# A change to a kernel

A Trainium2 kernel in raw Bass. Each change is traced through the code before it is run; then its result is given, and at the end why.

## The inputs

From the reference program:

~~~python
D_MODEL = 2048
BATCH = 1
SEQ = 512
DEPTH = 1
DEC_BATCH = 8
DEC_SEQ = 16
PAST_LEN = 128
CHUNK = 64
N_PREV_CHUNKS = 8
BAND_PAST = N_PREV_CHUNKS * CHUNK
BAND = BAND_PAST + CHUNK
C_CONV = D_MODEL // 2
C_ATTN = D_MODEL - C_CONV
HEAD_DIM = 64
N_HEADS = C_ATTN // HEAD_DIM
CONV_WIDTH = 31
REL_CLIP = 256
N_KEYS = 128
N_EXPERTS = N_KEYS * N_KEYS
PEER_HEADS = 8
PEER_TOPK = 16
D_KEY = 256
D_HALF = D_KEY // 2
PEER_BLOCK = 128
N_IN = 2 * C_CONV + 3 * C_ATTN
EPS = 1e-6
kernel_name = 'hybrid_conv_bandattn_peer_stream_step'
_drawn_inputs = setup_inputs
def setup_inputs(seed: int = 0) -> dict:
    key = jax.random.key(seed)
    ks = jax.random.split(key, 24)
    f32 = jnp.float32
    def nrm(k, shape, s):
        return s * jax.random.normal(k, shape, f32)
    cache_len = min(BAND_PAST, PAST_LEN)
    return {
        'x_prompt': nrm(ks[0], (BATCH, SEQ, D_MODEL), 1.0),
        'x_sample': nrm(ks[1], (DEC_BATCH, DEC_SEQ, D_MODEL), 1.0),
        'c_prompt': nrm(ks[2], (BATCH, D_MODEL), 1.0),
        'c_sample': nrm(ks[3], (DEC_BATCH, D_MODEL), 1.0),
        'cache_conv': nrm(ks[4], (DEPTH, DEC_BATCH, CONV_WIDTH - 1, C_CONV), 0.5),
        'cache_attn_k': nrm(ks[5], (DEPTH, DEC_BATCH, cache_len, N_HEADS, HEAD_DIM), 1.0),
        'cache_attn_v': nrm(ks[6], (DEPTH, DEC_BATCH, cache_len, N_HEADS, HEAD_DIM), 1.0),
        'norm1_g': 1.0 + nrm(ks[7], (DEPTH, D_MODEL), 0.05),
        'norm2_g': 1.0 + nrm(ks[8], (DEPTH, D_MODEL), 0.05),
        'w_ada': nrm(ks[9], (DEPTH, D_MODEL, 6 * D_MODEL), 0.5 * D_MODEL ** -0.5),
        'b_ada': nrm(ks[10], (DEPTH, 6 * D_MODEL), 0.02),
        'w_in': nrm(ks[11], (DEPTH, D_MODEL, N_IN), D_MODEL ** -0.5),
        'w_dw': nrm(ks[12], (DEPTH, CONV_WIDTH, C_CONV), CONV_WIDTH ** -0.5),
        'b_dw': nrm(ks[13], (DEPTH, C_CONV), 0.02),
        'conv_ln_g': 1.0 + nrm(ks[14], (DEPTH, C_CONV), 0.05),
        'conv_ln_b': nrm(ks[15], (DEPTH, C_CONV), 0.02),
        'rel_bias_table': nrm(ks[16], (DEPTH, N_HEADS, 2 * REL_CLIP + 1), 0.3),
        'w_out': nrm(ks[17], (DEPTH, D_MODEL, D_MODEL), D_MODEL ** -0.5),
        'w_pq': nrm(ks[18], (DEPTH, D_MODEL, PEER_HEADS * D_KEY), D_MODEL ** -0.5),
        'sub_keys': nrm(ks[19], (DEPTH, 2, N_KEYS, D_HALF), D_HALF ** -0.5),
        'u_experts': nrm(ks[20], (DEPTH, N_EXPERTS, D_MODEL), D_MODEL ** -0.5),
        'v_experts': nrm(ks[21], (DEPTH, N_EXPERTS, D_MODEL), 0.5),
        'final_g': 1.0 + nrm(ks[22], (D_MODEL,), 0.05),
    }
def setup_inputs(seed=0):
    import zlib
    import numpy as np
    out = dict(_drawn_inputs(seed))
    spreads = {}
    factors = {'norm2_g': 2.868,
     'b_dw': 6.945,
     'conv_ln_g': 5.151,
     'conv_ln_b': 8.0,
     'rel_bias_table': 4.572}
    for name, (base, spread) in spreads.items():
        noise = np.random.default_rng([zlib.crc32(name.encode()), seed]).standard_normal(out[name].shape)
        drawn = base * np.exp(spread * noise) if base else spread * noise
        out[name] = __import__('jax').numpy.asarray(drawn.astype(out[name].dtype))
    for name, factor in factors.items():
        out[name] = (out[name] * factor).astype(out[name].dtype)
    return out
~~~

## The kernel

This version passes the check below. Parts that the changes do not touch are left out, as marked.

~~~python
import concourse.bass as bass
from concourse import mybir
from contextlib import ExitStack
def hybrid_encoder_step(nc, ins, outs):
    F32 = mybir.dt.float32
    U32 = mybir.dt.uint32
    ALU = mybir.AluOpType
    ACT = mybir.ActivationFunctionType
    AX = mybir.AxisListType
    P = 128
    D = 2048
    KT = D // P
# ... lines 13 to 15 left out
    TP = 4
    T = TP + 1
# ... lines 18 to 30 left out
    NRING = 4
# ... lines 32 to 37 left out
    TX = 2
    TY = T - TX
    NX, NY = TX * P, TY * P
    NPY = NP - NX
    PW = 512
    PAIR = 2 * P
    ctx = ExitStack()
    with ctx:
        def sem(name):
            return ctx.enter_context(nc.semaphore(name))
        R0 = ctx.enter_context(nc.sbuf_tensor("R0", [P, NRING * KT * BW], F32))
        RB = ctx.enter_context(nc.sbuf_tensor("RB", [P, 32880], F32))
        MS = ctx.enter_context(nc.sbuf_tensor("MS", [P, 3776], F32))
        PB = [ctx.enter_context(nc.psum_tensor(f"bank{i}", [P, 512], F32)) for i in range(8)]
        def rb(a, n, p=P):
            return RB[0:p, a:a + n]
# ... lines 54 to 57 left out
        ring = R0[:, :].rearrange("p (s k n) -> p s k n", s=NRING, k=KT)
# ... lines 59 to 64 left out
        modT = misc(32 * 16).rearrange("p (k c) -> p k c", c=16)
        A1T = misc(16 * 16).rearrange("p (k c) -> p k c", c=16)
        prmT = misc(64)
# ... lines 68 to 75 left out
        part = sm[:, 24:44].rearrange("p (t c) -> p t c", c=4)
        ssq, rs, tmpa = sm[:, 0:5], sm[:, 8:13], sm[:, 16:21]
        nmax = sm[:, 44:50].rearrange("p (b n) -> p b n", b=2)
        esum = sm[:, 52:58].rearrange("p (b n) -> p b n", b=2)
# ... lines 80 to 86 stand in the diff
        junk1 = rb(18432, D)
        ccx = rb(18432, 2 * CC, 120).rearrange("p (h n) -> p h n", h=2)
        xt = [rb(KB + t * D, D) if t < TX else rb(UB + (t - TX) * D, D) for t in range(T)]
        ext = rb(24576, EXT, NH)
        hTX = rb(0, KT * NX).rearrange("p (k n) -> p k n", k=KT)
        hTY = rb(HY, KT * NY).rearrange("p (k n) -> p k n", k=KT)
        UPW, USW = CTX + NP, CTX + NS
        uP = rb(UB, CT * UPW).rearrange("p (c n) -> p c n", c=CT)
        uS = rb(UB + CT * UPW, CT * NB * USW).rearrange("p (c b n) -> p c b n", c=CT, b=NB)
        conv_out = rb(KB, CT * NT).rearrange("p (c n) -> p c n", c=CT)
        kT = rb(KB, CT * NT).rearrange("p (c n) -> p c n", c=CT)
        catX = rb(CX, KT * NX).rearrange("p (k n) -> p k n", k=KT)
        catY = rb(CY, KT * NY).rearrange("p (k n) -> p k n", k=KT)
# ... lines 100 to 107 left out
        ost = rb(29696, 2048).rearrange("p (b n) -> p b n", b=2)
# ... lines 109 to 117 left out
        vP = rb(HY + 4736, 2 * T * P).rearrange("p (b t n) -> p b t n", b=2, t=T)
        kC = rb(UB, 1024).rearrange("p (s n) -> p s n", s=NB)
        vC = rb(UB + 1024, 2048).rearrange("p (b s n) -> p b s n", b=2, s=NB)
        kCT = rb(UB + 3072, 2048).rearrange("p (b s n) -> p b s n", b=2, s=NB)
        qX = rb(UB + 5120, 1024).rearrange("p (s n) -> p s n", s=NB)
        qXd = bass.AP(tensor=qX.tensor, offset=qX.offset, ap=[list(qX.ap)[0], [P + NS, NB], [1, NS]])
# ... lines 124 to 129 stand in the diff
        n2Y = B2Y[0]
        h2TX = rb(UB, KT * NX).rearrange("p (k n) -> p k n", k=KT)
        h2TY = rb(CY, KT * NY).rearrange("p (k n) -> p k n", k=KT)
        q2s = VS.rearrange("p (b n) -> p b n", b=2)
# ... lines 134 to 162 left out
        turned = [late(3 * P).rearrange("p (o t) -> p o t", o=3) for i in range(2)]
# ... lines 164 to 196 left out
        s_small, s_x, s_cc, s_ext = sem("small_in"), sem("x_in"), sem("conv_cache_in"), sem("ext_saved")
        s_bada = sem("b_ada_in")
        s_const, s_pool = sem("consts"), sem("pool_chain")
        s_silu, s_setT, s_setE = sem("cond_silu"), sem("setup_transposed"), sem("setup_copied")
        mod_done, mod_free, mod_saved = sem("mod_done"), sem("mod_free"), sem("mod_saved")
        s_modT, s_A1 = sem("mod_transposed"), sem("A1_ready")
        s_sq, s_v1, s_r1, s_xn = sem("sumsq"), sem("var_ready"), sem("sqrt_ready"), sem("xn_ready")
        xT_done, xT_act, xT_dve = sem("xT_done"), sem("xT_copied_act"), sem("xT_copied_dve")
# ... lines 205 to 226 left out
        o_done, o_free = sem("wout_done"), sem("wout_free")
        s_h2, s_h2T, s_h2E = sem("h2_ready"), sem("h2_T"), sem("h2_copied")
        q_done, q_read, s_s, s_se = sem("q2_done"), sem("q2_read"), sem("key_scores"), sem("key_scores_read")
# ... lines 230 to 243 left out
        s_x1t = [sem(f"x1_saved_{t}") for t in range(T)]
# ... lines 245 to 253 left out
        class Chain:
            def __init__(self, eng, s):
                self.eng, self.s, self.n, self.base = eng, s, 0, 0
            def mark(self, ins):
                ins.then_inc(self.s, 1)
                self.n += 1
            def sync(self):
                self.eng.wait_ge(self.s, self.base + self.n)
            def link(self, ins):
                self.mark(ins)
                self.sync()
# ... lines 265 to 282 left out
        def _(sp):
            def load(name, j, col):
                sp.dma_start(ring[:, j], wv[name][:, :, bass.ds(col, BW)]).then_inc(w_in_s[j], 16)
# ... lines 286 to 308 left out
            def load_x_half(m, name, slot, at):
                half = m % 2
                sp.dma_start(wide[:, slot], wv[name][:, half * 8:half * 8 + 8, at:at + PW]).then_inc(w_in_s[slot], 16)
# ... lines 312 to 345 left out
            def load_pq(m):
                sp.dma_start(ring[:, m % 2], wv["w_pq"][:, :, m * BW:(m + 1) * BW]).then_inc(w_q[m % 2], 16)
            for m in range(NPH):
# ... lines 349 to 352 left out
                else:
                    sp.wait_ge(q_done, 2 * m - 2)
# ... lines 355 to 359 left out
            def block_used(b):
# ... lines 361 to 366 left out
                else:
                    sp.wait_ge(q_done, 16 + 4 * (b - 9))
            def load_quarter(n, name, at):
# ... lines 370 to 375 left out
                sp.dma_start(quad[:, q], wv[name][:, 4 * q:4 * q + 4, at:at + PW]).then_inc(w_in_s[q], 16)
# ... lines 377 to 379 left out
            def values_out(j):
                for t in range(TY):
# ... lines 382 to 384 left out
                    sp.dma_start(dst[:, j * PW:(j + 1) * PW], vstY[v]).then_inc(s_vsty[v % 2], 16)
            for n in range(24):
                if n in (0, 2):
                    sp.wait_ge(q_done, 14 + n)
# ... lines 389 to 391 left out
                if 19 <= n < 22:
                    i = n - 15
                    sp.wait_ge(s_oE, i - 1)
                    sp.dma_start(kvo["k", 0][i - 2] if i < 6 else kvo["k", 1], ost[:, i % 2]).then_inc(s_osty[i % 2], 16)
# ... lines 396 to 427 left out
            for t in range(TX, TP):
                sp.dma_start(x1[t], xp[t]).then_inc(s_x5, 16)
            sp.dma_start(x1[TP], xs).then_inc(s_x5, 16)
            spread(g1Y, 2, s_g1)
            spread(A2Y, 4, s_sc2)
            sp.dma_start(n2Y, rows(ins["norm2_g"].tensor, [[0, P]], D)).then_inc(s_n2, 16)
# ... lines 434 to 438 left out
            def x1_out(j, cols):
                for t in range(TX, T):
                    sp.wait_ge(o_free, 4 + 8 + 3 * j + t - TX + 1)
                    sp.dma_start(x1_d[t][:, cols], x1[t][:, cols]).then_inc(s_x1t[t], 16)
# ... lines 443 to 447 left out
            for t in range(TX, T):
                sp.wait_ge(s_h2, t + 1)
                sp.dma_start(h2_d[t], x1[t]).then_inc(s_h2s, 16)
            for b in range(11, 14):
                load_block(b, "w_pq", (b - 10) * PW)
            sp.wait_ge(q_done, 32)
# ... lines 454 to 462 left out
            def finals():
                sp.dma_start(g2b, rows(mod_d, [[0, P]], D, 5 * D)).then_inc(s_fin, 16)
                sp.dma_start(fgb, rows(ins["final_g"].tensor, [[0, P]], D)).then_inc(s_fin, 16)
# ... lines 466 to 497 left out
            sp.wait_ge(s_yst, 16 * T)
        @block.gpsimd
        def _(pool):
            ch = Chain(pool, s_pool)
            dma = pool.dma_start
            dma(cnd[0:1, :], ins["c_prompt"]).then_inc(s_small, 16)
            dma(cnd[1:NCND, :], ins["c_sample"]).then_inc(s_small, 16)
# ... lines 505 to 510 stand in the diff
            dma(mrow, rows(ins["b_ada"].tensor, [[0, NCND]], 2 * D)).then_inc(s_bada, 16)
            dma(mrow2, rows(ins["b_ada"].tensor, [[0, NCND]], 4 * D, 2 * D)).then_inc(s_bada, 16)
            ch.link(pool.memset(ident, 0.0))
            pool.affine_select(out=ident, in_=ident, compare_op=ALU.not_equal, fill=1.0, base=0,
# ... lines 515 to 517 left out
            ch.link(pool.memset(blockmask, 0.0))
            ch.link(pool.affine_select(out=bm, in_=bm, compare_op=ALU.is_ge, fill=FAR, base=0,
# ... lines 520 to 522 left out
            for t in range(TP):
                dma(xt[t], xp[t]).then_inc(s_x, 16)
            dma(xt[TP], xs).then_inc(s_x, 16)
            dma(outs["new_conv_sample"].rearrange("l b k c -> (l b) k c")[:, 0:CTX - NS, :],
                ins["cache_conv"].rearrange("l b k c -> (l b) k c")[:, NS:CTX, :]).then_inc(s_cso, 16)
            pool.wait_ge(s_sq, 5)
            ccv = ins["cache_conv"].rearrange("l (h b) k c -> (l h) (b k) c", h=2)
            for h in range(2):
                dma(ccx[:, h], ccv[h]).then_inc(s_cc, 16)
            pool.wait_ge(s_setE, 2)
            dma(ext_d[:, 0, :], ext).then_inc(s_ext, 16)
            pool.wait_ge(mod_free, 4 + NM)
            dma(mod_d[:, 2 * D:], mrow2).then_inc(mod_saved, 16)
            pool.wait_ge(s_ext, 16)
            dma(ext_d[:, 1:, :], ext_d[:, 0:1, :].to_broadcast([NH, P - 1, EXT])).then_inc(s_ext, 16)
            for v in range(2 * TX):
                j, t = divmod(v, TX)
                pool.wait_ge(z_free, 2 + 16 + v + 1)
                dma(kvo["v", 0][t][:, j * PW:(j + 1) * PW], vst[v]).then_inc(s_vst[v], 16)
            def rows_stored(i):
                if i < 2:
                    pool.wait_ge(s_oE, i + 1)
                if i == 0:
                    dma(outs["new_conv_prompt"].rearrange("l o k c -> (l o k) c"), ost[0:CTX, 0]).then_inc(s_ost[0], 16)
                elif i == 1:
                    for b in range(NB):
                        dma(outs["new_conv_sample"].rearrange("l b k c -> (l b) k c")[b, CTX - NS:, :],
                            ost[NS * b:NS * b + NS, 1]).then_inc(s_ost[1], 16)
                else:
                    dma(kvo["k", 0][i - 2], ost[:, i % 2]).then_inc(s_ost[i % 2], 16)
# ... lines 553 to 556 left out
            def first_values(hp):
# ... lines 558 to 560 left out
                dma(vPX[:, pb], kvo["v", 0].rearrange("t p n -> p t n")[:, 0:TX, cs]).then_inc(s_vx[pb], 16)
            for hp in range(NH // 2):
# ... lines 563 to 565 left out
                if hp == 1:
# ... lines 567 to 569 left out
                    dma(g1X, rows(mod_d, [[0, P]], D, 2 * D)).then_inc(s_g1x, 16)
                    dma(A2X, rows(mod_d, [[0, P]], D, 4 * D)).then_inc(s_sc2x, 16)
                    dma(B2X, rows(mod_d, [[0, P]], D, 3 * D)).then_inc(s_sh2x, 16)
                    dma(n2X, rows(ins["norm2_g"].tensor, [[0, P]], D)).then_inc(s_n2x, 16)
            pool.wait_ge(pv_done, NH)
            for t in range(TX):
                dma(x1[t], xp[t]).then_inc(s_x5x, 16)
# ... lines 577 to 583 left out
            for j, cols in ((2, slice(0, 3 * PW)), (3, slice(3 * PW, D))):
                for t in range(TX):
                    pool.wait_ge(o_free, 4 + 2 * j + t + 1)
                    dma(x1_d[t][:, cols], x1[t][:, cols]).then_inc(s_x1t[t], 16)
            pool.wait_ge(s_h2E, 4 * TX)
            pool.iota(iota_u, pattern=[[1, TOPK]], base=0, channel_multiplier=0).then_inc(s_iota, 1)
            def gather(dst, table, T_, c, signal):
                pool.sem_inc(pool_passed, 1)
                pool.indirect_dma_start(dst, None, table,
                                        bass.IndirectOffsetOnAxis(ap=expert[T_ % 2][:, c:c + 1], axis=0)).then_inc(signal, 16)
# ... lines 594 to 607 left out
            pool.wait_ge(s_h2, TX)
# ... lines 609 to 633 left out
            for i in range(2):
                pool.wait_ge(s_vsty[i], 16 * 3)
        @block.tensor
        def _(pe):
# ... lines 638 to 645 stand in the diff
            for h in range(2):
                t = tr(PB[6][:, h * P:(h + 1) * P], skn[:, h], P)
            t.then_inc(s_setT, 1)
            pe.wait_ge(s_silu, 1)
            for k in range(KT):
                t = tr(PB[7][:, 9 * k:9 * k + 9], cnd[:, k * P:(k + 1) * P], NCND)
            t.then_inc(s_setT, 1)
            pe.wait_ge(s_setE, 6)
            def modulate(n, b, slot):
                pe.wait_ge(mod_free, n + 1)
                for k in range(KT):
                    g = k % 4
                    m = pe.matmul(PB[4 + b][32 * g:32 * g + NCND, 0:BW], cT[:, k, :],
                                  ring[:, slot, k, :], start=(k < 4), stop=(k >= KT - 4))
                m.then_inc(mod_done, 1)
            def turn_mods(m):
# ... lines 662 to 664 left out
                t.then_inc(s_modT, 1)
            def turn_x(g0, g1):
                pe.wait_ge(s_xn, T)
                for g in range(g0, g1):
                    if g >= 3:
                        pe.wait_ge(xT_act, g - 2)
                    for i in range(4):
                        src = xt[i][:, g * P:(g + 1) * P] if g < KT else xt[TP][:, (4 * (g - KT) + i) * P:][:, 0:P]
                        t = tr(PB[g % 3][:, i * P:(i + 1) * P], src, P)
                    t.then_inc(xT_done, 1)
            def turn_conv_cache():
                pe.wait_ge(s_cc, 32)
                pe.wait_ge(xT_act, KT + 4)
                for c2 in range(4):
                    if c2 == 3:
                        pe.wait_ge(cc_E, 1)
                    for i in range(4):
                        c, h = 2 * c2 + i // 2, i % 2
                        t = tr(PB[c2 % 3][:, i * 120:(i + 1) * 120], ccx[:, h, c * P:(c + 1) * P], 120)
                    t.then_inc(cc_T, 1)
            for n in range(NM1):
                pe.wait_ge(w_in_s[n % 4], 16 * (n // 4 + 1))
                for i in range(2):
                    k = 2 * (n % 8) + i
                    for m in range(4):
                        mm = pe.matmul(PB[4 + n // 8][32 * m:32 * m + NCND, :], cT[:, k, :],
                                       tall[:, n % 4, i, m * PW:(m + 1) * PW], start=(k == 0), stop=(k == KT - 1))
                mm.then_inc(mod_done, 1)
                if 7 <= n < 12:
                    turn_x(4 * (n - 7), 4 * (n - 6))
                if n == 12:
                    turn_conv_cache()
                    for m in range(4, 8):
# ... lines 698 to 705 stand in the diff
                    w = weights[:, k]
                    for i, src in enumerate(srcs):
                        m = pe.matmul(PB[2 * par + i][:, 0:src.shape[-1]], w, src[:, k],
                                      start=(k == 0), stop=(k == KT - 1))
                m.then_inc(signal, 1)
            pe.wait_ge(cc_E, 4)
            def glu_and_modulation(i, first):
                for b in range(2):
                    pe.wait_ge(w_in_s[b], i * 16 + 16 * 5)
                    for c in range(2):
                        pe.wait_ge(z_free, i * 4 + (2 * b + c + 1))
                        project((hTX, hTY), ring[:, b, :, c * P:(c + 1) * P], c, z_done, first and b == c == 0)
# ... lines 718 to 746 left out
            def channel_sum(bank, src, wait, used):
                for c in range(CT):
# ... lines 749 to 751 left out
                    m = pe.matmul(PB[bank + 1][:, 0:P], mean_w, src(c)[:, NP:NT], start=(c == 0), stop=(c == CT - 1))
# ... lines 753 to 762 left out
            for m in range(2):
                for half in range(2):
                    first_rows(m, half)
            first_rows(2, 0)
# ... lines 767 to 776 stand in the diff
            first_rows(4, 1)
            pe.wait_ge(s_tE, 4)
            channel_sum(6, lambda c: ysq[:, c % 2], s_ysq, s_ysq_used)
            first_rows(5, 0)
            first_rows(5, 1)
            pe.wait_ge(s_lnv, 1)
            for u in range(4):
                j, t = divmod(u, TX)
                pe.wait_ge(z_free, 2 + 24 + u + 1)
                turn_rows(4 + u, ost[:, t, j * PW:(j + 1) * PW], 4 + u)
            def rows_out(i):
                if i >= 1:
                    pe.wait_ge(s_oE, i if i == 1 else i - 2)
                for c in range(CT):
                    src = (uL[:, c] if i == 0 else uC[:, c] if i == 1
# ... lines 792 to 806 left out
            def first_turn(h):
# ... lines 808 to 813 left out
                tr(PB[2 + b][:, 2 * P:3 * P], sPX[:, b, 1, 128:256], P).then_inc(pt_ready, 1)
# ... lines 815 to 834 left out
            def turn_h2(t, x):
                pe.wait_ge(s_h2, t + 1)
                for q in range(4):
                    for i in range(4):
                        k = 4 * q + i
                        m = tr(PB[4 * (t % 2) + q][:, i * P:(i + 1) * P], x[:, k * P:(k + 1) * P], P)
                    m.then_inc(s_h2T, 1)
# ... lines 842 to 850 left out
            def key_queries(G, src, tiles):
                for n in range(16):
                    m, c = divmod(n, 2)
                    if c == 0:
# ... lines 855 to 861 stand in the diff
                        if n == 1:
                            key_scores(G, 1, tiles)
                key_scores(G, 15, tiles)
            pe.wait_ge(s_cat, CT)
            pe.wait_ge(pv_read, NH)
            for j in range(4):
                for half in range(2):
                    weights_in(half)
                    for t in range(TX):
                        v = TX * j + t
                        if half == 0:
                            pe.wait_ge(o_free, v + 1)
                        m = half_rows(catX, half, half, t, v % 4)
                        if half:
                            m.then_inc(o_done, 1)
                        elif t == TX - 1:
                            m.then_inc(w_used, 1)
# ... lines 879 to 886 stand in the diff
            def quarter_columns(src, q, c, bank):
                for i in range(4):
                    m = pe.matmul(PB[bank][:, 0:NY], quad[:, q, i, c * P:(c + 1) * P], src[:, 4 * q + i],
                                  start=(q + i == 0), stop=(q + i == 6))
                return m
            def quarter_rows(src, q, t, bank):
                for i in range(4):
                    m = pe.matmul(PB[bank][:, :], src[:, 4 * q + i, t * P:(t + 1) * P], quad[:, q, i, :],
# ... lines 895 to 946 left out
            def turn_weights(h):
# ... lines 948 to 958 left out
                tr(PB[5][:, 0:P], sS[:, b, P:2 * P], P).then_inc(pt_ready, 1)
# ... lines 960 to 987 left out
            for j in range(4):
                for q in range(4):
                    weights_in(q)
                    for t in range(TY):
                        v = j * TY + t
                        if q == 0 and v >= 6:
                            pe.wait_ge(o_free, 4 + 8 + v - 5)
# ... lines 995 to 999 left out
            pe.wait_ge(o_free, 4 + 8 + 12)
            for t in range(TX, T):
                if t == TX + 1:
                    pe.wait_ge(s_sq, 2 * T)
                if t == TX + 2:
                    pe.wait_ge(s_h2E, 4 * (TX + 1))
                turn_h2(t, x1[t])
            pe.wait_ge(s_h2E, 4 * T)
            for b in range(4):
                for q in range(4):
                    weights_in(q)
                    for c in range(4):
# ... lines 1012 to 1015 left out
                        if q == 3:
                            m.then_inc(q_done, 1)
# ... lines 1018 to 1043 left out
            def dense(pair):
                pe.wait_ge(w_read, 64 * (pair + 1))
                for i in range(NKEY):
                    slot, landed = v_slot(pair, i)
                    pe.wait_ge(v_piece[slot], landed)
                    for h in range(2):
                        for q in range(4):
                            x = pe.matmul(PB[4 * h + q][:, :], W[:, i, h * P:(h + 1) * P],
                                          vring[slot][:, q * PW:(q + 1) * PW], start=(i == 0), stop=(i == NKEY - 1))
# ... lines 1053 to 1056 left out
                for t in (2 * pair, 2 * pair + 1):
                    turn_picks(t)
                for t in (2 * pair, 2 * pair + 1):
                    scatter_tokens(t)
                dense(pair)
# ... lines 1062 to 1068 stand in the diff
                if t >= 1:
                    act.wait_ge(s_sq, t)
                A(junk1, xt[t], ACT.Square, accum_out=ssq[:, t:t + 1]).then_inc(s_sq, 1)
            act.wait_ge(s_v1, 1)
            A(rs, tmpa, ACT.Sqrt).then_inc(s_r1, 1)
            act.wait_ge(s_setE, 6)
            for g in range(KT + 4):
                act.wait_ge(xT_done, g + 1)
                if g < KT:
                    A(hTX[:, g], PB[g % 3][:, 0:NX], ACT.Copy)
                    A(hTY[:, g, 0:NPY], PB[g % 3][:, NX:NP], ACT.Copy).then_inc(xT_act, 1)
                else:
                    A(hTY[:, 4 * (g - KT):4 * (g - KT) + 4, NPY:NY], PB[g % 3][:, :].rearrange("p (k n) -> p k n", k=4),
                      ACT.Copy).then_inc(xT_act, 1)
            act.wait_ge(s_A1, 1)
            act.wait_ge(xT_act, KT + 4)
            for k in range(KT):
                A(hTX[:, k], hTX[:, k], ACT.Identity, scale=A1T[:, k, 0:1], bias=modT[:, k, 0:1]).then_inc(xT_act, 1)
            act.sem_inc(z_free, 2)
            for n in range(16):
# ... lines 1089 to 1091 left out
                if kind == 0:
                    A(uP[:, c, CTX:CTX + NX], pa[:, 0:NX], ACT.Copy)
                    A(uP[:, c, CTX + NX:], pb[:, 0:NPY], ACT.Copy)
                    A(uS[:, c, :, CTX:], pb[:, NPY:NY].rearrange("p (b s) -> p b s", s=NS), ACT.Copy).then_inc(z_free, 1)
                else:
                    if c >= 2:
                        act.wait_ge(s_u, c - 1)
                    A(sig[:, c % 2, 0:NX], pa[:, 0:NX], ACT.Sigmoid)
                    A(sig[:, c % 2, NX:NT], pb[:, 0:NY], ACT.Sigmoid).then_inc(z_free, 1)
            def keep_columns(n, dst, scale=1.0):
                act.wait_ge(z_done, n + 1)
                A(dst, PB[n % 4][:, 0:dst.shape[-1]], ACT.Copy, scale=scale).then_inc(z_free, 1)
            def turned_rows(u, dst):
                t = u % 2
                act.wait_ge(s_tT, u + 1)
                A(dst[:, :, t * P:(t + 1) * P], PB[6 + t if u < 4 else u][:, :].rearrange("p (c n) -> p c n", c=4),
                  ACT.Copy).then_inc(s_tE, 1)
            act.wait_ge(s_u, 8)
            for v in range(4):
                keep_columns(16 + v, vst[v])
            act.wait_ge(mod_saved, 16)
# ... lines 1113 to 1118 stand in the diff
                        act.wait_ge(s_tT, t + 1)
                    keep_columns(20 + 2 * j + t, qst[:, t], -DH ** -0.5)
                for t in range(TX):
                    turned_rows(2 * j + t, catX[:, CT + 4 * j:CT + 4 * j + 4])
# ... lines 1123 to 1125 left out
            for c in range(CT):
                act.wait_ge(s_xc, c + 1)
                if c >= 2:
                    act.wait_ge(s_ysq_used, c - 1)
                A(ysq[:, c % 2], conv_out[:, c], ACT.Square).then_inc(s_ysq, 1)
            for t in range(TX):
# ... lines 1132 to 1144 stand in the diff
            def keep_rows(i):
                n = CTX if i == 0 else P
                act.wait_ge(s_oT, i + 1 if i < 2 else i - 1)
                if i < 2:
                    act.wait_ge(s_ost[i], 16)
                elif i == 6:
# ... lines 1151 to 1153 left out
                A(ost[0:n, i % 2, 0:512], PB[6][0:n, :], ACT.Copy)
                A(ost[0:n, i % 2, 512:1024], PB[7][0:n, :], ACT.Copy).then_inc(s_oE, 1)
            act.wait_ge(s_uc, 1)
            def first_exp(h):
# ... lines 1158 to 1160 left out
                A(sPX[:, b, 1], sPX[:, b, 1], ACT.Exp, scale=-1.0, bias=nmax[:, b, 1:2], accum_out=esum[:, b, 1:2]).then_inc(ex_ready, 1)
            def first_copy(h):
# ... lines 1163 to 1166 left out
                A(pTX[:, b], PB[2 + b][:, 0:384], ACT.Copy).then_inc(pt_read, 1)
            def first_out(h):
# ... lines 1169 to 1171 left out
                A(catX[r, CT + hp], PB[4 + b][r, 0:NX], ACT.Copy).then_inc(pv_read, 1)
# ... lines 1173 to 1181 left out
            def row_squares(t, x, ready):
                act.wait_ge(o_free, ready)
                for c in range(4):
                    if t >= 1:
                        act.wait_ge(s_sq, T + t)
                    m = A(PB[4 + c][:, :], x[:, c * 512:(c + 1) * 512], ACT.Square, accum_out=part[:, t, c:c + 1])
                m.then_inc(s_sq, 1)
                act.wait_ge(s_v1, t + 2)
                A(rs[:, t:t + 1], tmpa[:, t:t + 1], ACT.Sqrt).then_inc(s_r1, 1)
            def keep_h2T(t, dst, at):
                for q in range(4):
                    act.wait_ge(s_h2T, 4 * t + q + 1)
                    A(dst[:, 4 * q:4 * q + 4, at * P:(at + 1) * P],
                      PB[4 * (t % 2) + q][:, :].rearrange("p (k n) -> p k n", k=4), ACT.Copy).then_inc(s_h2E, 1)
            def keep_scores(G, n, dst, tiles):
                b = n % 2
                act.wait_ge(s_s, 16 * G + n + 1)
                A(dst[:, 0:tiles, n], PB[4 + 2 * b][:, 0:tiles * P].rearrange("p (t n) -> p t n", t=tiles), ACT.Copy).then_inc(s_se, 1)
            def keep_queries(G, dst, tiles):
                for n in range(16):
                    act.wait_ge(q_done, 16 * G + n + 1)
                    if n >= 2:
                        act.wait_ge(s_s, 16 * G + n - 1)
                    bank = PB[n % 4 if G else 2 * (n % 2)]
                    A(q2s[:, n % 2, 0:tiles * P], bank[:, 0:tiles * P], ACT.Copy).then_inc(q_read, 1)
# ... lines 1207 to 1216 stand in the diff
            for c in range(CT):
                keep_columns(36 + c, kT[:, c, NX:NT])
            for i in range(4, 7):
                keep_rows(i)
            for i in range(4):
                act.wait_ge(s_vst[i], 16)
            for v in range(2 * TY):
                act.wait_ge(z_done, 44 + v + 1)
                A(vstY[v], PB[v][:, :], ACT.Copy).then_inc(z_free, 1)
            def copy_pT(h):
                act.wait_ge(pt_ready, NH + h + 1)
                act.wait_ge(pv_done, NH + h)
                A(pT[:, 0:512], PB[3][:, :], ACT.Copy)
                A(pT[:, 512:1024], PB[4][:, :], ACT.Copy)
                A(pT[:, 1024:1152], PB[5][:, 0:P], ACT.Copy).then_inc(pt_read, 1)
            def head_out(h):
# ... lines 1233 to 1236 left out
                A(catY[r, CT + hp, NPY:NY], PB[7][r, 0:P], ACT.Copy).then_inc(pv_read, 1)
            def head_weights(h):
# ... lines 1239 to 1244 left out
                A(sS[:, b], sS[:, b], ACT.Copy, scale=esum[:, b, 2:3]).then_inc(p_ready, 1)
            for h in range(-1, NH + 2):
                if h % 2 == 1 and h + 1 < NH:
# ... lines 1248 to 1257 left out
                    A(kCT[:, hp % 2, 4:8, :], PB[4][:, :].rearrange("p (s n) -> p s n", s=4), ACT.Copy).then_inc(kct_E, 1)
                if 0 <= h < NH:
# ... lines 1260 to 1264 left out
                    A(sS[:, b], sS[:, b], ACT.Exp, scale=-1.0, bias=nmax[:, b, 2:3], accum_out=esum[:, b, 2:3]).then_inc(ex_ready, 1)
# ... lines 1266 to 1284 left out
            def copy_turned(t):
                act.wait_ge(tr_done, t + 1)
                A(turned[t % 2], PB[4 + t % 2][:, 0:3 * P].rearrange("p (o t) -> p o t", o=3), ACT.Copy).then_inc(tr_read, 1)
# ... lines 1288 to 1292 left out
            def second_rows(n):
                act.wait_ge(oh_abs, rows_made(n, ACT_ROWS))
                A(oneh[n % 4][:, 1], oneh[n % 4][:, 1], ACT.Relu, scale=-1.0, bias=ones).then_inc(oh_act, 1)
            def keep_W(t):
# ... lines 1297 to 1305 left out
                for n in range(n0, n1):
                    at = (t % 2) * P + 4 * (n - n0)
                    act.wait_ge(oh_used, n + 1)
                    A(W[:, :, at:at + 4], PB[n % 4][:, :].rearrange("p (t i) -> p i t", t=4), ACT.Copy).then_inc(w_read, 1)
# ... lines 1310 to 1319 left out
            def row_sqrt(n, at, w):
                act.wait_ge(f_v, n + 1)
                A(fin[:, at + 2 * w:at + 3 * w], fin[:, at + w:at + 2 * w], ACT.Sqrt).then_inc(f_r, 1)
            def last_squares(n, x, junk, at):
                act.wait_ge(f_x, n + 1)
                A(junk, x, ACT.Square, accum_out=fin[:, at:at + 1]).then_inc(s_sq, 1)
# ... lines 1326 to 1355 left out
        def _(dve):
            ch = Chain(dve, s_dve)
            V = nc.vector
            STT, TT, TS, CP = V.scalar_tensor_tensor, V.tensor_tensor, V.tensor_scalar, V.tensor_copy
            def refine(r, v, t):
                ch.link(TT(t, r, r, ALU.mult))
                ch.link(TT(t, t, v, ALU.mult))
                ch.link(TS(t, t, -0.5, 1.5, ALU.mult, ALU.add))
# ... lines 1364 to 1375 stand in the diff
            CP(cT, PB[7][:, 0:9 * KT].rearrange("p (k c) -> p k c", c=9)).then_inc(s_setE, 1)
            dve.wait_ge(s_setE, 6)
            dve.wait_ge(s_bada, 32)
            def modulated(n, m, b):
                dve.wait_ge(mod_done, n + 1)
                for g in range(4):
                    t = TT(m, PB[4 + b][32 * g:32 * g + NCND, 0:BW], m, ALU.add)
                    if g < 3:
                        ch.link(t)
                t.then_inc(mod_free, 1)
            def first_block(m):
                dve.wait_ge(mod_done, 16 if m < 4 else 8)
                row, g = mrow[:, m * PW:(m + 1) * PW], m % 4
                TT(row, PB[5 if m < 4 else 4][32 * g:32 * g + NCND, :], row, ALU.add).then_inc(mod_free, 2)
            dve.wait_ge(s_sq, T)
            ch.link(TS(tmpa, ssq, 1.0 / D, EPS, ALU.mult, ALU.add))
            dve.sem_inc(s_v1, 1)
            dve.wait_ge(s_r1, 1)
            ch.link(V.reciprocal(rs, rs))
            ch.link(refine(rs, tmpa, ssq))
            for t in range(T):
                TS(xt[t], xt[t], rs[:, t:t + 1], None, ALU.mult).then_inc(s_xn, 1)
# ... lines 1398 to 1406 left out
            dve.wait_ge(s_modT, 8)
            ch.link(CP(modT[:, :, 0:9], PB[3][:, :].rearrange("p (k c) -> p k c", c=16)[:, :, 0:9]))
            STT(out=A1T[:, :, 0:9], in0=modT[:, KT:, 0:9], scalar=1.0,
                in1=prmT[:, 0:KT].unsqueeze(2).to_broadcast([P, KT, 9]), op0=ALU.add, op1=ALU.mult).then_inc(s_A1, 1)
            dve.wait_ge(s_A1, 1)
            dve.wait_ge(xT_act, KT + 4)
            for k in range(KT):
# ... lines 1414 to 1417 left out
                TT(o, o, modT[:, k, 1:9].unsqueeze(2).to_broadcast([P, NB, NS]), ALU.add).then_inc(xT_dve, 1)
# ... lines 1419 to 1421 left out
            def gated(c):
                dve.wait_ge(z_free, 2 + c // 2 * 4 + 2 + c % 2 + 1)
                TT(uP[:, c, CTX:], uP[:, c, CTX:], sig[:, c % 2, 0:NP], ALU.mult)
                TT(uS[:, c, :, CTX:], uS[:, c, :, CTX:], sig[:, c % 2, NP:NT].rearrange("p (b s) -> p b s", s=NS),
                   ALU.mult).then_inc(s_u, 1)
            def conv(c):
# ... lines 1428 to 1434 left out
                for k in range(WID):
# ... lines 1436 to 1440 left out
                    else:
# ... lines 1442 to 1448 left out
                        ch.mark(STT(out=oS, in0=iS, scalar=w, in1=oS, op0=ALU.mult, op1=ALU.add))
# ... lines 1450 to 1457 left out
                    conv(2 * i - 1)
                two_blocks(8 * i + 6)
                gated(2 * i + 1)
            conv(6)
# ... lines 1462 to 1467 stand in the diff
                TT(conv_out[:, c, NP:NT], conv_out[:, c, NP:NT], PB[5][:, 0:P], ALU.subtract).then_inc(s_xc, 1)
            dve.wait_ge(s_ysq_used, CT)
            v, r = ysq[:, 0], ysq[:, 1]
            ch.mark(TS(v[:, 0:NP], PB[6][:, :], EPS, None, ALU.add))
            ch.link(TS(v[:, NP:NT], PB[7][:, 0:P], EPS, None, ALU.add))
            dve.sem_inc(s_lnv, 1)
            dve.wait_ge(s_lnr, 1)
            ch.link(V.reciprocal(r, r))
            ch.link(refine(r, v, lnt))
            for c in range(CT):
                TT(conv_out[:, c], conv_out[:, c], r, ALU.mult).then_inc(s_lnx, 1)
# ... lines 1479 to 1483 left out
            def first_max(h):
# ... lines 1485 to 1490 left out
                TTR(sPX[:, b, 1], PB[b][:, 0:256], biasPX[:, h % 4], 1.0, 3e38, ALU.add, ALU.min, nmax[:, b, 1:2]).then_inc(mx_ready, 1)
            def first_norm(h):
                b = h % 2
                dve.wait_ge(ex_ready, h + 1)
                ch.link(V.reciprocal(esum[:, b, 0:2], esum[:, b, 0:2]))
                TS(sPX[:, b, 0, 128:256], sPX[:, b, 0, 128:256], esum[:, b, 0:1], None, ALU.mult)
                TS(sPX[:, b, 1], sPX[:, b, 1], esum[:, b, 1:2], None, ALU.mult).then_inc(p_ready, 1)
# ... lines 1498 to 1502 left out
                    first_max(h + 1)
                first_norm(h)
            def residual(v, j, x, g):
                dve.wait_ge(o_done, v + 1)
# ... lines 1507 to 1514 stand in the diff
                ch.link(TS(v, q, 1.0 / D, EPS, ALU.mult, ALU.add))
                dve.sem_inc(s_v1, 1)
# ... lines 1517 to 1522 stand in the diff
            dve.wait_ge(s_x5x, 16 * TX)
            dve.wait_ge(s_g1x, 16)
            for i in range(4):
                dve.wait_ge(s_vst[i], 16)
            for v in range(4 * TX):
                j, t = divmod(v, TX)
                residual(v, j, x1[t], g1X)
                if v == 3:
                    dve.wait_ge(s_sc2x, 16)
# ... lines 1532 to 1540 stand in the diff
                dve.sem_inc(dve_passed, 1)
            def choose(g, k):
                t, h = divmod(g, NPH)
                at = slice(h * TOPK, (h + 1) * TOPK)
                here = t < TX or (t == TX and h < HEADS)
# ... lines 1546 to 1554 left out
                if k == 0:
# ... lines 1556 to 1559 left out
                    dve.sem_inc(dve_passed, 1)
# ... lines 1561 to 1574 left out
                elif k == 5:
                    if h == NPH - 1 and t >= 2:
                        dve.sem_inc(S_free, 1)
# ... lines 1578 to 1594 left out
                elif k == 12:
                    if h == NPH - 1:
                        dve.sem_inc(sub_rdy, 1)
# ... lines 1598 to 1611 left out
                else:
                    CP(expert[t % 2][:, at], tef).then_inc(idx_rdy, 1)
            def weigh_picks(t, k):
# ... lines 1615 to 1624 left out
                else:
                    dve.wait_ge(gel_rdy, t + 1)
                    TT(w, w, dots[t % 2], ALU.mult).then_inc(w_rdy, 1)
# ... lines 1628 to 1640 left out
            def row_scale(n, at, w):
                ch.link(TS(fin[:, at + w:at + 2 * w], fin[:, at:at + w], 1.0 / D, EPS, ALU.mult, ALU.add))
                dve.sem_inc(f_v, 1)
# ... lines 1644 to 1646 left out
            def row_out(x, at):
                STT(out=x, in0=x, scalar=fin[:, at:at + 1], in1=fgb, op0=ALU.mult, op1=ALU.mult).then_inc(s_y, 1)
            def drain():
                dve.wait_ge(vp_used, NKEY)
                for h in range(2):
                    for q in range(4):
                        CP(kept[h][:, q * PW:(q + 1) * PW], PB[4 * h + q][:, :]).then_inc(acc_read, 1)
# ... lines 1654 to 1668 left out
            def last_rows():
# ... lines 1670 to 1672 left out
                TT(x1r[2], x1r[2], acc, ALU.add).then_inc(f_x, 1)
                dve.wait_ge(vp_used, NKEY * 2)
                dve.wait_ge(s_x1l, 32)
                for h in range(2):
# ... lines 1677 to 1680 left out
                    TT(x1r[h], x1r[h], accd[h], ALU.add).then_inc(f_x, 1)
                dve.wait_ge(s_sq, 2 * T + 1)
                row_scale(1, 10, 1)
                row_out(x1r[2], 13)
                dve.wait_ge(s_sq, 2 * T + 3)
# ... lines 1686 to 1691 left out
            def step(n):
                g, s = divmod(n, TOPK)
                t, h = divmod(g, NPH)
                if n == TX * P:
                    dve.wait_ge(s_h2, TX + 1)
# ... lines 1697 to 1732 left out
            dve.wait_ge(s_h2E, 4 * TX)
# ... lines 1734 to 1762 left out
            def pair_queries(hp):
                CP(qXd, catY[:, CT + hp, NPY:NY].rearrange("p (b s) -> p b s", s=NS)).then_inc(s_qx, 1)
# ... lines 1765 to 1783 left out
            for v in range(4 * TY):
# ... lines 1785 to 1788 left out
                TT(x[:, at], x[:, at], wtmp[:, v % 2], ALU.add).then_inc(o_free, 1)
                if v == 1:
                    dve.wait_ge(s_sc2, 16 * (1 + NB))
                    dve.wait_ge(s_n2, 16)
                    for b in range(2):
                        STT(out=A2Y[b], in0=A2Y[b], scalar=1.0, in1=n2Y, op0=ALU.add, op1=ALU.mult).then_inc(s_A2, 1)
# ... lines 1795 to 1809 left out
            for p in range(NPH * TOPK):
                dve.wait_ge(pick_in[p % NPICK], 16 * (p // NPICK + 1 + (NG * TOPK // NU if p % NPICK < NU else 0)))
                if p == 0:
                    dve.wait_ge(w_rdy, T)
                else:
                    dve.wait_ge(v_used, p)
                STT(out=acc, in0=pick_rows[p % NPICK], scalar=weight[TP][:, p:p + 1], in1=acc,
                    op0=ALU.mult, op1=ALU.add).then_inc(v_used, 1)
# ... lines 1818 to 1827 left out
def kernel(**inputs):
# ... lines 1829 to 1833 left out
    arrays, ins, outs = {}, {}, {}
    for name in _INS:
        a = _np.ascontiguousarray(inputs[name])
        arrays[f"in_{name}"] = a
        ins[name] = nc.dram_tensor(f"in_{name}", a.shape, _mybir.dt.from_np(a.dtype), kind="ExternalInput").ap()
    for name, shape in _OUTS:
        outs[name] = nc.dram_tensor(f"out_{name}", shape, _mybir.dt.float32, kind="ExternalOutput").ap()
# ... lines 1841 to 1843 left out
~~~

## The check

Each version is built for the chip and then run in the instruction-level simulator with its race detector on. The run must end, and the outputs must be finite and agree with the reference within bounds. A version can fail by a data race, a semaphore race, a deadlock, NaN or inf, wrong values, a read of memory that it has not written, or a refusal by the build. The simulator fills memory that was never written with NaN and refuses most reads of bytes that still belong to an earlier tile. The race detector takes semaphore waits and drains, with what follows from them, as order. Queue order serves between TensorE's matmuls and transposes, except in the row-tile case below; on another engine it does not order a compute instruction's write after an earlier compute instruction's read, whatever the distance. It also counts as data races, when nothing orders them, two engines on one PSUM bank and 32-partition quadrant, reads included; two matmuls from different row tiles of one tiling mode into one bank and quadrant; and two Pool instructions in which different Q7 cores both read or both write the same 16 partitions, the cores being counted from each operand's start partition. A wait on an engine's compute instruction covers its earlier compute instructions. Most reads of SBUF or PSUM bytes last written under another tensor's name are refused, padding included.

## Change 1, to the kernel above

~~~diff
--- before.py
+++ after.py
@@ -80,7 +80,7 @@
         HY, CX, CY, KB, UB = 4096, 10240, 14336, 20480, 25600
         mrow = RB[32:32 + NCND, CX:CX + 2 * D]
         cnd = rb(4096, D, NCND)
-        prm = rb(6144, P, 40)
+        prm = rb(6144, P, 56)
         wdw = rb(6272, CC, WID)
         skn = rb(7296, 2 * P).rearrange("p (h n) -> p h n", h=2)
         mrow2 = rb(CX, 4 * D, NCND)
@@ -124,6 +124,10 @@
         x1 = [rb(t * D, D) if t < TX else rb(HY + (t - TX) * D, D) for t in range(T)]
         otmp = VS[:, 0:2 * PW].rearrange("p (b n) -> p b n", b=2)
         g1X, A2X, B2X, n2X = (R0[:, 8192 + i * D:8192 + (i + 1) * D] for i in range(4))
+        xnX = [n2X, g1X]
+        B2T = modT[:, 0]
+        sc2T = modT[:, 1]
+        A2T = modT[:, 2]
         g1Y = [rb(KB + i * D, D) for i in range(2)]
         A2Y = [rb(KB + (2 + i) * D, D) for i in range(2)]
         B2Y = [rb(KB + 4 * D, D), rb(KB, D)]
@@ -505,6 +509,7 @@
             dma(prm[0:16, :], ins["norm1_g"].rearrange("l (k p) -> (l k) p", p=P)).then_inc(s_small, 16)
             for i, n in enumerate(("b_dw", "conv_ln_g", "conv_ln_b")):
                 dma(prm[16 + 8 * i:24 + 8 * i, :], ins[n].rearrange("l (k p) -> (l k) p", p=P)).then_inc(s_small, 16)
+            dma(prm[40:56, :], ins["norm2_g"].rearrange("l (k p) -> (l k) p", p=P)).then_inc(s_small, 16)
             dma(wdw, ins["w_dw"].rearrange("l k c -> (l k) c")).then_inc(s_small, 16)
             dma(skn, ins["sub_keys"].rearrange("l h n d -> n (l h) d")).then_inc(s_small, 16)
             dma(ext[:, 255:EXT - 1], ins["rel_bias_table"].rearrange("l h n -> (l h) n")[:, 0:384]).then_inc(s_small, 16)
@@ -638,8 +643,8 @@
             def tr(out, in_, k):
                 return pe.transpose(out, in_, ident[0:k, 0:k])
             pe.wait_ge(s_const, 1)
-            pe.wait_ge(s_small, 16 * 9)
-            tr(PB[4][:, 0:40], prm, 40).then_inc(s_setT, 1)
+            pe.wait_ge(s_small, 16 * 10)
+            tr(PB[4][:, 0:56], prm, 56).then_inc(s_setT, 1)
             for c in range(CT):
                 t = tr(PB[5][:, 32 * c:32 * c + WID], wdw[:, c * P:(c + 1) * P], WID)
             t.then_inc(s_setT, 1)
@@ -698,8 +703,12 @@
                         turn_mods(m)
             for m in range(4):
                 turn_mods(m)
-            def project(srcs, weights, par, signal, scaled=False):
+            def project(srcs, weights, par, signal, scaled=False, turned=False):
                 for k in range(KT):
+                    if turned and k % 4 == 0:
+                        pe.wait_ge(s_h2E, k // 2 + 2)
+                    elif turned and k % 4 == 2:
+                        pe.wait_ge(xT_dve, KT + k // 2 + 1)
                     if scaled:
                         pe.wait_ge(xT_act, KT + 4 + k + 1)
                         pe.wait_ge(xT_dve, k + 1)
@@ -767,10 +776,14 @@
             first_rows(2, 1)
             first_rows(3, 0)
             pe.wait_ge(mod_free, 4 + NM)
+            for k in range(2 * KT):
+                t = tr(PB[4][:, k:k + 1], mrow2[0:1, D + k * P:D + (k + 1) * P], 1)
+            t.then_inc(s_modT, 1)
             turn_queries(0)
             first_rows(3, 1)
             pe.wait_ge(s_const, 2)
             pe.wait_ge(s_conv, 1)
+            pe.wait_ge(s_A1, 2)
             channel_sum(4, lambda c: conv_out[:, c], None, None).then_inc(s_mean, 1)
             first_rows(4, 0)
             turn_queries(1)
@@ -855,7 +868,7 @@
                         pe.wait_ge(w_q[m % 2], 16 * (4 * G + m // 2 + 1))
                     if n >= 2:
                         pe.wait_ge(q_read, 16 * G + n - 1)
-                    project((src,), ring[:, m % 2, :, c * P:(c + 1) * P], n % 2, q_done)
+                    project((src,), ring[:, m % 2, :, c * P:(c + 1) * P], n % 2, q_done, turned=(n == 0))
                     if n >= 1:
                         if n != 2:
                             key_scores(G, n - 1, tiles)
@@ -879,8 +892,11 @@
             pe.wait_ge(o_free, 4 + 8)
             pe.wait_ge(s_sq, T + TX)
             for t in range(TX):
-                turn_h2(t, x1[t])
-            pe.wait_ge(s_h2E, 4 * TX)
+                pe.wait_ge(s_xn, T + t + 1)
+                for k in range(KT):
+                    m = tr(PB[k // 2][:, (k % 2) * NX + t * P:(k % 2) * NX + (t + 1) * P], xnX[t][:, k * P:(k + 1) * P], P)
+                    if t == TX - 1 and k % 2:
+                        m.then_inc(s_h2T, 1)
             key_queries(0, h2TX, TX)
             pe.wait_ge(q_read, 16)
             pe.wait_ge(s_se, 16)
@@ -1062,7 +1078,7 @@
         @block.scalar
         def _(act):
             A = nc.scalar.activation
-            act.wait_ge(s_small, 16 * 9)
+            act.wait_ge(s_small, 16 * 10)
             A(cnd, cnd, ACT.Silu).then_inc(s_silu, 1)
             act.wait_ge(s_x, 16 * T)
             for t in range(T):
@@ -1113,6 +1129,8 @@
             for c in range(CT):
                 A(uC[:, c].rearrange("p (b s) -> p b s", s=NS), uS[:, c, :, CTX:], ACT.Copy)
             A(uL, uP[:, :, NP:NP + CTX], ACT.Copy).then_inc(s_uc, 1)
+            act.wait_ge(s_modT, 9)
+            A(modT[:, 0:2], PB[4][:, 0:2 * KT].rearrange("p (o k) -> p o k", o=2), ACT.Copy).then_inc(s_A1, 1)
             for j in range(2):
                 for t in range(TX):
                     if j:
@@ -1132,13 +1150,13 @@
                 keep_columns(24 + t, ost[:, t, 0:PW])
             act.wait_ge(s_lnv, 1)
             A(ysq[:, 1], ysq[:, 0], ACT.Sqrt).then_inc(s_lnr, 1)
-            for t in range(TX):
-                keep_columns(26 + t, ost[:, t, PW:2 * PW])
             for c in range(CT):
                 act.wait_ge(s_lnx, c + 1)
                 for dst, part_ in ((catX[:, c], conv_out[:, c, 0:NX]), (catY[:, c], conv_out[:, c, NX:NT])):
                     m = A(dst, part_, ACT.Silu, scale=prmT[:, 24 + c:25 + c], bias=prmT[:, 32 + c:33 + c])
                 m.then_inc(s_cat, 1)
+            for t in range(TX):
+                keep_columns(26 + t, ost[:, t, PW:2 * PW])
             act.wait_ge(s_cat, CT)
             for u in range(4):
                 turned_rows(4 + u, kT[:, 4 * (u // 2):4 * (u // 2) + 4])
@@ -1207,10 +1225,21 @@
                     if n >= 1:
                         keep_scores(G, n - 1, dst, tiles)
                 keep_scores(G, 15, dst, tiles)
+            for c in range(4):
+                for t in range(TX):
+                    act.wait_ge(o_free, 4 + 2 * c + t + 1)
+                    m = A(rb(UB + (2 * c + t) * PW, PW), x1[t][:, c * PW:(c + 1) * PW], ACT.Square, accum_out=part[:, t, c:c + 1])
+                    if c == 3:
+                        m.then_inc(s_sq, 1)
             for t in range(TX):
-                row_squares(t, x1[t], 4 + 6 + t + 1)
-            for t in range(TX):
-                keep_h2T(t, h2TX, t)
+                act.wait_ge(s_v1, t + 2)
+                A(rs[:, t:t + 1], tmpa[:, t:t + 1], ACT.Sqrt).then_inc(s_r1, 1)
+            act.wait_ge(s_A1, 3)
+            for k in range(KT):
+                if k // 2 % 2 == 0:
+                    act.wait_ge(s_h2T, k // 2 + 1)
+                    A(h2TX[:, k], PB[k // 2][:, k % 2 * NX:(k % 2 + 1) * NX], ACT.Identity,
+                      scale=A2T[:, k:k + 1], bias=B2T[:, k:k + 1]).then_inc(s_h2E, 1)
             keep_queries(0, SX, TX)
             for c in range(CT):
                 keep_columns(28 + c, catY[:, CT + c], -DH ** -0.5)
@@ -1364,12 +1393,12 @@
                 return TT(r, r, t, ALU.mult)
             dve.sem_inc(mod_free, 4)
             dve.sem_inc(o_free, 4)
-            dve.wait_ge(s_small, 16 * 9)
+            dve.wait_ge(s_small, 16 * 10)
             ch.link(TS(ext[:, 255:EXT - 1], ext[:, 255:EXT - 1], -1.0, None, ALU.mult))
             CP(ext[:, 0:255], ext[:, 255:256].to_broadcast([NH, 255])).then_inc(s_setE, 1)
             V.memset(ext[:, EXT - 1:EXT], 0.0).then_inc(s_setE, 1)
             dve.wait_ge(s_setT, 3)
-            CP(prmT[:, 0:40], PB[4][:, 0:40]).then_inc(s_setE, 1)
+            CP(prmT[:, 0:56], PB[4][:, 0:56]).then_inc(s_setE, 1)
             CP(wdT[:, :, 0:WID], PB[5][:, 0:256].rearrange("p (c k) -> p c k", k=32)[:, :, 0:WID]).then_inc(s_setE, 1)
             CP(skT, PB[6][:, 0:256].rearrange("p (h n) -> p h n", h=2)).then_inc(s_setE, 1)
             dve.wait_ge(s_setT, 4)
@@ -1462,6 +1491,8 @@
             conv(7)
             ch.sync()
             dve.sem_inc(s_conv, 1)
+            dve.wait_ge(s_A1, 2)
+            STT(out=A2T, in0=sc2T, scalar=1.0, in1=prmT[:, 40:56], op0=ALU.add, op1=ALU.mult).then_inc(s_A1, 1)
             dve.wait_ge(s_mean, 1)
             for c in range(CT):
                 TT(conv_out[:, c, 0:NP], conv_out[:, c, 0:NP], PB[4][:, :], ALU.subtract)
@@ -1507,8 +1538,7 @@
                 at = slice(j * PW, (j + 1) * PW)
                 ch.link(TT(otmp[:, v % 2], PB[v % 4][:, :], g[:, at], ALU.mult))
                 TT(x[:, at], x[:, at], otmp[:, v % 2], ALU.add).then_inc(o_free, 1)
-            def norm_tile(t, scale, shift):
-                x = x1[t]
+            def row_scales(t):
                 r, v, q = rs[:, t:t + 1], tmpa[:, t:t + 1], ssq[:, t:t + 1]
                 dve.wait_ge(s_sq, T + t + 1)
                 ch.link(V.tensor_reduce(q, part[:, t], AX.X, ALU.add))
@@ -1517,6 +1547,9 @@
                 dve.wait_ge(s_r1, t + 2)
                 ch.link(V.reciprocal(r, r))
                 ch.link(refine(r, v, q))
+            def norm_tile(t, scale, shift):
+                x, r = x1[t], rs[:, t:t + 1]
+                row_scales(t)
                 dve.wait_ge(s_x1t[t], 32)
                 ch.link(STT(out=x, in0=x, scalar=r, in1=scale, op0=ALU.mult, op1=ALU.mult))
                 TT(x, x, shift, ALU.add).then_inc(s_h2, 1)
@@ -1532,9 +1565,22 @@
                     dve.wait_ge(s_n2x, 16)
                     STT(out=A2X, in0=A2X, scalar=1.0, in1=n2X, op0=ALU.add, op1=ALU.mult).then_inc(s_A2, 1)
             dve.wait_ge(s_A2, 1)
+            for t in range(TX):
+                row_scales(t)
+                ch.mark(TS(xnX[t], x1[t], rs[:, t:t + 1], None, ALU.mult))
+                ch.sync()
+                dve.sem_inc(s_xn, 1)
+            dve.wait_ge(s_A1, 3)
+            for k in range(KT):
+                if k // 2 % 2:
+                    dve.wait_ge(s_h2T, k // 2 + 1)
+                    TS(h2TX[:, k], PB[k // 2][:, k % 2 * NX:(k % 2 + 1) * NX], A2T[:, k:k + 1], B2T[:, k:k + 1],
+                       ALU.mult, ALU.add).then_inc(xT_dve, 1)
             dve.wait_ge(s_sh2x, 16)
             for t in range(TX):
-                norm_tile(t, A2X, B2X)
+                dve.wait_ge(s_x1t[t], 32)
+                ch.link(TT(x1[t], xnX[t], A2X, ALU.mult))
+                TT(x1[t], x1[t], B2X, ALU.add).then_inc(s_h2, 1)
             A16 = [P, TOPK, TOPK]
             def settle():
                 ch.sync()
~~~

### Trace

1. Hunks in order.
- `prm` grows to 56 partitions.
- New views: `xnX` over `n2X`/`g1X`; `B2T`, `sc2T`, `A2T` over `modT` rows 0 to 2.
- Pool adds a tenth `s_small` DMA.
- PE: waits 160 and transposes 56 rows into PB[4].
- `project` gains `turned` waits on `s_h2E` and `xT_dve`.
- PE turns 32 pieces of `mrow2` into PB[4], with `s_modT` and a wait on `s_A1`.
- PE turns `xnX` into all eight banks.
- ACT: the new `modT` copy, `keep_columns(26+t)` moved, squares sent to RB at UB, half of `h2TX` written.
- DVE: `prmT` of 56, `A2T`, `row_scales`, `xnX`, the other half of `h2TX`, `x1` rewritten last.

2. Setup. `prm` covers columns 6144 to 6271 and `wdw` starts at 6272. The DMA fills partitions 40 to 55, a [16,128] view of `norm2_g`. Small loads go from 9 to 10, and PE, ACT and DVE all now wait 160. The transpose takes [56,128] with `ident[0:56,0:56]` to [128,56]. `prmT = misc(64)` holds 56. DVE's copy increments `s_setE`, and `dve.wait_ge(s_setE, 6)` precedes any reading of it. Nothing is unwritten here.

3. Which modulation do the new transposes take? `mrow2` holds b_ada columns 2D to 6D, so offset D is 3D (shift, as `B2X` loads from 3D) and 2D is 4D (scale, as `A2X` loads). k=0..15 gives shift, k=16..31 scale. Row 0 is the prompt, and both TX tiles are prompt tiles. ACT copies 32 columns as [2,16] into `modT[:, 0:2]`, so `B2T` is shift and `sc2T` scale. `A2T` = (scale+1)*`prmT[:, 40:56]`. Values agree with the old path.

4. Ordering of that block. PE waits `mod_free` 4+NM, so DVE has finished writing `mrow2` and reading banks 4 and 5. `s_modT` reaches 8 through `turn_mods`, then 9, and ACT waits 9. `s_A1` counts 1 (DVE), 2 (ACT), 3 (DVE after waiting 2); each value has a single cause. `channel_sum(4, ...)` overwrites PB[4] only behind `pe.wait_ge(s_A1, 2)`, so it cannot meet ACT's read.

Is old `modT` still being read? ACT read `modT[:,k,0:1]` and DVE `modT[:,k,0:1]` and `modT[:,k,1:9]` while scaling. `project(..., scaled)` waits for `xT_act` and `xT_dve` of every k, and ACT then waited on `z_done`, so all those reads precede ACT's overwrite. DVE's `A2T` write follows `s_A1` 2 and inherits that.

5. Who overwrites `mrow2` (10240 to 18431) while PE reads 12288 to 16383? ACT's first `catX` writes come through `turned_rows`, after `s_tT` from `turn_queries(0)`, which PE issues after the transposes. `qst` is written after `s_modT` 9. `uC` and `uL` are written after `mod_saved` but before `s_modT` 9; their addresses stand in left-out lines, so an overlap cannot be shown.

6. Could this hang? ACT needs `z_done` for 16..19 and `mod_saved`, neither of which needs the new values. PE issues the transposes before `turn_queries(0)`. DVE waits `s_A1` 2 after `s_conv`, and PE's `channel_sum` waits both. No cycle.

7. Moved `keep_columns(26+t)`. It reads PB[2] and PB[3]. The silu loop needs `s_lnx` from DVE, which needs `s_lnr`, already issued. PE stops at `z_free` 29 and 30 for u=2,3 until the silus pass. `turned_rows` writes `kT` over `conv_out` after `act.wait_ge(s_cat, CT)`. The order of `z_free` increments is unchanged.

8. Squares. Junk slot 2c+t runs 0..7, filling UB to UB+4095, exactly `h2TX`, each once. The first waits `o_free` 5, the last 12. `s_sq` becomes T+1 and T+2 at c=3. DVE's `row_scales(0)` waits 6, and `s_v1` 2, `s_r1` 2 follow; then 7, 3, 3. Later `row_squares(2)` waits `s_sq` 7, which is met. Rewriting `h2TX` follows `s_h2T`, behind PE's `s_sq` wait, so the junk has landed.

9. `xnX`. `n2X` was read by the `A2X` operation, and `dve.wait_ge(s_A2, 1)` covers it. `g1X` was read by a linked `residual`. Each `xnX[t]` is written, then `ch.sync()`, then `s_xn` 6 and 7; PE waits 6 and 7.

10. Turning. t=0 writes columns (k%2)*256..+127, t=1 the next 128. At t=1, odd k increments `s_h2T`: k=1 gives 1, k=15 gives 8. ACT takes banks 0,2,4,6, DVE 1,3,5,7, so no bank has two readers. Earlier uses of banks 4 to 7 are behind `pv_read` and `s_sq`; 0 to 3 behind `o_free` 12. DVE's TS has one PSUM tensor and two fp32 [P,1] scalars in SBUF; the Trainium skill's PSUM page allows one PSUM tensor input and does not count pointer scalars.

11. `turned` counts. k=0 needs `s_h2E` 2 (ACT did 0,1); k=4 needs 4; k=12 needs 8. k=2 needs `xT_dve` 18 (DVE did 2,3 after 16); k=14 needs 24. n=0 overwrites PB[0] only after ACT read it; n=1 takes PB[2] after everything. Later totals are unchanged: 8 for `s_h2T` and `s_h2E`, so the TY waits from 9 on still fit.

12. What else relied on `s_h2E` 8? Formerly it followed `s_h2` 2. Now `x1[t]` is finished by `TT(x1[t], xnX[t], A2X, ...)` and `B2X` after DVE's half, so `s_h2E` 8 can precede them. Two kept waits lose that: Pool's `iota_u` and `dve.wait_ge(s_h2E, 4 * TX)`. If `iota_u` or DVE's first scratch lay in upper R0 (`g1X`, `A2X`, `B2X`, `n2X`), a write would be unordered with these reads. Those addresses are in left-out lines. Pool also has `pool.wait_ge(s_h2, TX)` before later work, so operations needing its gathers follow finished `x1`.

13. `x1` overwrite: `s_x1t` 32 covers both stores, `s_sq` covers ACT's squares, `ch.sync()` DVE's reads, and PE no longer reads `x1` for TX. The first TT is linked.

14. Weighing. Counts, banks, operands and values agree on every printed path. The riskiest new access is DVE's late reading of `xnX`, `A2X` and `B2X` after `s_h2E` may be full; the printed `pool.wait_ge(s_h2, TX)` closes the gathers, but `iota_u` and DVE's scratch stay unseen. A pass is expected, narrowly; a failure would be a data race there.

Verdict before the run: it passes the check (chance of passing: 57 in 100).

### Result

The version passed the check. It also gave the right result on a Trainium2 chip.

## Why change 1 passed

A near version failed with a data race:

~~~text
PsumBankConflict: PSUM bank conflict (core 0): Activation READ(bank0) and the earlier DVE READ(bank0) both use PSUM bank 0, partitions 0-31, and nothing orders them: the earlier instruction is DVE instruction #915 and engine Activation is only synchronized with DVE instructions through #914.
[cut]
~~~

From that version to this one:

~~~diff
--- before.py
+++ after.py
@@ -706,6 +706,7 @@
             def project(srcs, weights, par, signal, scaled=False, turned=False):
                 for k in range(KT):
-                    if turned and k % 2 == 0:
-                        pe.wait_ge(s_h2E, k // 2 + 1)
+                    if turned and k % 4 == 0:
+                        pe.wait_ge(s_h2E, k // 2 + 2)
+                    elif turned and k % 4 == 2:
                         pe.wait_ge(xT_dve, KT + k // 2 + 1)
                     if scaled:
@@ -1235,7 +1236,9 @@
                 A(rs[:, t:t + 1], tmpa[:, t:t + 1], ACT.Sqrt).then_inc(s_r1, 1)
             act.wait_ge(s_A1, 3)
-            for k in range(0, KT, 2):
-                act.wait_ge(s_h2T, k // 2 + 1)
-                A(h2TX[:, k], PB[k // 2][:, 0:NX], ACT.Identity, scale=A2T[:, k:k + 1], bias=B2T[:, k:k + 1]).then_inc(s_h2E, 1)
+            for k in range(KT):
+                if k // 2 % 2 == 0:
+                    act.wait_ge(s_h2T, k // 2 + 1)
+                    A(h2TX[:, k], PB[k // 2][:, k % 2 * NX:(k % 2 + 1) * NX], ACT.Identity,
+                      scale=A2T[:, k:k + 1], bias=B2T[:, k:k + 1]).then_inc(s_h2E, 1)
             keep_queries(0, SX, TX)
             for c in range(CT):
@@ -1569,7 +1572,9 @@
                 dve.sem_inc(s_xn, 1)
             dve.wait_ge(s_A1, 3)
-            for k in range(1, KT, 2):
-                dve.wait_ge(s_h2T, k // 2 + 1)
-                TS(h2TX[:, k], PB[k // 2][:, NX:2 * NX], A2T[:, k:k + 1], B2T[:, k:k + 1], ALU.mult, ALU.add).then_inc(xT_dve, 1)
+            for k in range(KT):
+                if k // 2 % 2:
+                    dve.wait_ge(s_h2T, k // 2 + 1)
+                    TS(h2TX[:, k], PB[k // 2][:, k % 2 * NX:(k % 2 + 1) * NX], A2T[:, k:k + 1], B2T[:, k:k + 1],
+                       ALU.mult, ALU.add).then_inc(xT_dve, 1)
             dve.wait_ge(s_sh2x, 16)
             for t in range(TX):
~~~

The easiest place to break is the split of the transposed tiles between two readers. PE packs two k per bank: `PB[k // 2]`, columns `(k % 2) * NX`. ACT takes k with `k // 2 % 2 == 0`, that is 0, 1, 4, 5, 8, 9, 12, 13, in banks 0, 2, 4, 6. DVE takes k with `k // 2 % 2` nonzero, in banks 1, 3, 5, 7. Each bank therefore has one reader between PE's last write, waited for through `s_h2T`, and PE's next write.

The near version split by parity of k. ACT read `PB[k // 2][:, 0:NX]` and DVE read `PB[k // 2][:, NX:2 * NX]`, so for k=0 and k=1 both read bank 0 after the same wait, `s_h2T` 1, with nothing between them. The message names that pair: an Activation read and a DVE read of bank 0, partitions 0-31. The columns are disjoint, but the rule goes by bank and quadrant, reads included. The check states it, and the Trainium skill's PSUM page measured ScalarE-read with VectorE-read colliding on trn2, disjoint columns too.

PE's waits follow the new split: k=0 waits `s_h2E` 2, k=2 waits `xT_dve` 18, k=12 waits `s_h2E` 8, k=14 waits `xT_dve` 24.

The trace in hindsight. The forecast was right. Step 10 decided it: "ACT takes banks 0,2,4,6, DVE 1,3,5,7, so no bank has two readers", which is the very property the near version lacked. Step 11's counts (2, 4, 8 and 18, 24) recount correctly. Step 12 goes too far on DVE's own scratch: the first TT of each tile is linked, as step 13 says, so DVE's later writes follow its reads of `xnX` and `A2X`, and on DVE only the last read of `B2X` was open. The final weighing looked elsewhere: it called DVE's late reads of `xnX`, `A2X` and `B2X` the riskiest access and left `iota_u` and DVE's scratch open, on left-out lines. The pass shows no unordered access there in the simulator. Step 5's doubt about where `uC` and `uL` lie also rested on left-out lines; the pass settles it the same way.

To carry over. When ACT and DVE share the evacuation of PSUM, map each loop index to its bank and check that no bank and quadrant falls to both engines unordered, even for reads of disjoint columns.
